# A change to a kernel

A Trainium2 kernel in raw Bass. Each change is traced through the code before it is run; then its result is given, and at the end why.

## The inputs

From the reference program:

~~~python
D_MODEL = 1024
BATCH = 1
SEQ = 1024
DEPTH = 2
DEC_BATCH = 1
DEC_SEQ = 256
PAST_LEN = 128
N_MIXERS = 2
N_ATTN_LAYERS = (DEPTH + 1) // 2
N_SSM_LAYERS = DEPTH // 2
GROUP_PATTERNS = ((128, 1), (512, 4), (2048, 16))
N_ATT_GROUPS = len(GROUP_PATTERNS)
HEADS_PER_GROUP = 16
HEAD_DIM = 64
ATT_WIDTH = HEADS_PER_GROUP * HEAD_DIM
ATT_IN_COLS = N_ATT_GROUPS * 3 * ATT_WIDTH + ATT_WIDTH
ROPE_THETA = 10000.0
SSM_WIDTH = D_MODEL
SSM_GROUP = 16
SSM_GROUPS = SSM_WIDTH // SSM_GROUP
SSM_STATE = 64
SSM_CHUNK = 128
DT_MIN = 0.001
DT_MAX = 0.1
NORM_EPS = 1e-6
kernel_name = "hybrid_dilated_attn_s5_encoder"
~~~

The reference program's inputs, by name, type and shape:

~~~text
x_prompt: float32 [1, 1024, 1024]
x_sample: float32 [1, 256, 1024]
attn_norm: float32 [1, 1024]
attn_w_in: float32 [1, 1024, 10240]
attn_w_out: float32 [1, 1024, 1024]
ssm_norm: float32 [1, 1024]
ssm_w_in: float32 [1, 1024, 2048]
ssm_a_re: float32 [1, 2, 64, 64]
ssm_a_im: float32 [1, 2, 64, 64]
ssm_log_step: float32 [1, 2, 64]
ssm_b_re: float32 [1, 2, 64, 64, 16]
ssm_b_im: float32 [1, 2, 64, 64, 16]
ssm_c_re: float32 [1, 2, 64, 16, 64]
ssm_c_im: float32 [1, 2, 64, 16, 64]
ssm_d: float32 [1, 1024]
ssm_w_glu: float32 [1, 1024, 1024]
ssm_b_glu: float32 [1, 1024]
ssm_w_out: float32 [1, 1024, 1024]
final_norm: float32 [1024]
~~~

## The kernel

This version passes the check below. Parts that the changes do not touch are left out, as marked.

~~~python
import math
from contextlib import ExitStack, contextmanager
import concourse.bass as bass
from concourse import mybir
F32 = mybir.dt.float32
F32R = mybir.dt.float32r
ALU = mybir.AluOpType
ACT = mybir.ActivationFunctionType
AX = mybir.AxisListType
P = 128
D = 1024
KT = D // P
PROMPT, SAMPLE = 1024, 256
TOK = PROMPT + SAMPLE
TILES = TOK // P
PT = PROMPT // P
GROUPS = 3
HEADS = 16
# ... lines 19 to 25 left out
CHUNKS = ((0, 512), (512, 512), (1024, 256))
BIG = 1e30
SG, SC, SS = 64, 16, 64
L = 8
NC = TOK // L
PC, SCH = PROMPT // L, SAMPLE // L
GB = 8
NB = SG // GB
SCOLS = NC + 2
TWO_PI = 6.283185307179586
POWER_TASKS = 2 * NB
# ... lines 37 to 60 left out
    first = len(value_blocks(g)) - 2
# ... lines 62 to 70 left out
    return own + [(PROMPT, P), (PROMPT + P, P)]
# ... lines 72 to 77 stand in the diff
        return self.ctx.enter_context(self.nc.sbuf_tensor(f"{self.stage}_{name}", shape, dt))
# ... lines 79 to 93 stand in the diff
    pe.matmul(out, lh, rl, start=False, stop=False)
    return pe.matmul(out, ll, rh, start=False, stop=last)
# ... lines 96 to 107 left out
    hi, lo = hT
# ... lines 109 to 113 left out
        g = m.sb("gain", [P, D])
        ident = m.sb("ident", [P, P])
# ... lines 116 to 120 left out
        const_in = m.sem("const_in")
        x_in = [m.sem(f"x_in{b}") for b in range(2)]
        squared, rooted, inverted = m.sem("squared"), m.sem("rooted"), m.sem("inverted")
        normed, turned, hi_out, lo_out = m.sem("normed"), m.sem("turned"), m.sem("hi_out"), m.sem("lo_out")
        block = ctx.enter_context(m.block())
        @block.sync
        def _(sp):
            sp.dma_start(g[:], gain).then_inc(const_in, 16)
            sp.dma_start(ident[:], ident_d).then_inc(const_in, 16)
            for i in range(TILES):
                if i >= 2:
                    sp.wait_ge(normed, i - 1)
                sp.dma_start(xt[:, i % 2], x[i * P:(i + 1) * P, :]).then_inc(x_in[i % 2], 16)
# ... lines 134 to 177 left out
        def _(pe):
            pe.wait_ge(const_in, 32)
            for i in range(TILES):
                pe.wait_ge(normed, i + 1)
                for h in range(2):
                    if i >= 2:
                        pe.wait_ge(lo_out, 2 * (i - 2) + h + 1)
                    for k in range(4):
                        last = pe.transpose(banks[:, 2 * (i % 2) + h, k * P:(k + 1) * P],
                                            hn[:, i % 2, (4 * h + k) * P:(4 * h + k + 1) * P], ident[:])
                    last.then_inc(turned, 1)
# ... lines 189 to 193 left out
K_TILE, Q_TILE, V_TILE = range(3)
def chunk_slot(c):
    return (CHUNK_MMS * (c + 1) - 1) // PER_SLOT
def attend_stage(nc, w_att, tables, masks_d, ident_d, hT, o_scratch, st_scratch, ab_d, seeds, placed_d):
    with ExitStack() as ctx:
        m = Mem(nc, ctx, "att")
        raw = m.sb("raw", [P, 2, KT, P])
        wh = m.sb("wh", [P, 3, KT, P], F32R)
        wl = m.sb("wl", [P, 3, KT, P], F32R)
        rope = m.sb("rope", [P, 2, TOK])
        mask = m.sb("mask", [P, MASK_COLS])
        ident = m.sb("ident", [P, P])
# ... lines 206 to 218 left out
        st = m.sb("stats", [P, TILES, HEADS, 2])
        pj = m.ps("pj", [P, 3, 512])
# ... lines 221 to 223 left out
        const_in = m.sem("const_in")
        raw_in = [m.sem(f"raw_in{b}") for b in range(2)]
        w_hi, w_lo = m.sem("w_hi"), m.sem("w_lo")
# ... lines 227 to 229 left out
        scored, masked, expd, turned, turn_out, summed, o_out = (
            m.sem(n) for n in ("scored", "masked", "expd", "turned", "turn_out", "summed", "o_out"))
# ... lines 232 to 234 left out
        block = ctx.enter_context(m.block())
# ... lines 236 to 246 left out
        def _(sp):
            def raw_load(n):
                if n >= 2:
                    sp.wait_ge(w_hi, n - 1)
                    sp.wait_ge(w_lo, n - 1)
                sp.dma_start(raw[:, n % 2], w_att[n // 3, n % 3]).then_inc(raw_in[n % 2], 16)
# ... lines 253 to 275 left out
            def load_seed(task):
                kind, b = divmod(task, NB)
                if task >= 1:
                    sp.wait_ge(pool_step, POWER_END[task - 1])
                    kind1, b1 = divmod(task - 1, NB)
                    sp.dma_start(placed_d[kind1][b1], place[:].rearrange("p r g t c -> p r g (t c)"))\
                      .then_inc(place_stored, 16)
                if task < POWER_TASKS:
                    sp.dma_start(seed[:], seeds[kind][:, :, b * GB:(b + 1) * GB]).then_inc(seed_in, 16)
# ... lines 285 to 298 left out
            for att, proj in steps():
                if proj is not None and proj + 1 < UNITS:
# ... lines 301 to 314 stand in the diff
            sp.wait_ge(place_stored, 16 * POWER_TASKS)
            sp.wait_ge(o_stored, 16 * 3 * UNITS)
            sp.wait_ge(st_stored, 16 * 3 * GROUPS)
# ... lines 318 to 577 left out
def combine_stage(nc, w_z, ident_d, hT, o_scratch, st_scratch, y_scratch, placed_f, f_scratch):
    W = 512
    NH = W // HD
# ... lines 581 to 587 stand in the diff
        ft = m.sb("ft", [P, 4, 2, P])
        wh = m.sb("wh", [P, 2, KT, W], F32R)
        wl = m.sb("wl", [P, 2, KT, W], F32R)
        st = m.sb("stats", [P, TILES, GROUPS, HEADS, 2])
# ... lines 592 to 596 left out
        ident = m.sb("ident", [P, P])
# ... lines 598 to 601 left out
        zb = m.ps("z", [P, 2, 512])
# ... lines 603 to 609 stand in the diff
        w_hi, w_lo, z_done, gated, turned, yt_out, shares, exps, mul, mul2, y_done = (
            m.sem(n) for n in ("w_hi", "w_lo", "z_done", "gated", "turned", "yt_out", "shares", "exps", "mul",
                               "mul2", "y_done"))
        block = ctx.enter_context(m.block())
        def heads(half):
# ... lines 615 to 624 stand in the diff
                    sp.wait_ge(y_done, n - 1)
                for g in range(GROUPS):
                    sp.dma_start(o[:, n % 2, g], o_scratch[g][i * P:(i + 1) * P, W * half:W * half + W])\
                      .then_inc(o_in[n % 2], 16)
            for k in range(2 * KT):
# ... lines 630 to 637 stand in the diff
                if n - 2 < FT:
# ... lines 639 to 651 left out
            for b in range(2):
# ... lines 653 to 662 stand in the diff
                if n < STEPS:
                    act.wait_ge(z_done, n + 1)
# ... lines 665 to 670 stand in the diff
                        act.wait_ge(yt_stored[(n - 1) % 2], 16 * ((n - 1) // 2))
                    act.copy(yt[:, (n - 1) % 2], tb[:, (n - 1) % 2]).then_inc(yt_out, 1)
                if 1 <= n <= FT:
# ... lines 674 to 676 left out
                    for h in range(2):
                        act.copy(ft[:, 2 * h:2 * h + 2], fb[:, h].rearrange("p (g r n) -> p g r n", g=2, r=2))\
# ... lines 679 to 688 stand in the diff
            dve.tensor_tensor(total[:], top[:], st[:, :, 2, :, 0], ALU.min).then_inc(shares, 1)
# ... lines 690 to 707 left out
            for n in range(STEPS):
# ... lines 709 to 718 left out
                dve.tensor_tensor(o[:, n % 2, 0], o[:, n % 2, 0], o[:, n % 2, 2], ALU.add).then_inc(mul, 1)
                dve.wait_ge(mul, 4 * n + 4)
                dve.wait_ge(gated, n + 1)
# ... lines 722 to 727 stand in the diff
            for n in range(STEPS):
                half, i = divmod(n, TILES)
                pool.wait_ge(o_in[n % 2], 48 * (n // 2 + 1))
                v = o[:, n % 2, 2].rearrange("p (h d) -> p h d", d=HD)
                w = share[:, 2, i, heads(half)].unsqueeze(2).to_broadcast([P, NH, HD])
# ... lines 733 to 739 stand in the diff
                    if n >= 2:
                        pe.wait_ge(gated, n - 1)
                    for k in range(KT):
                        if i == 0:
                            pe.wait_ge(w_lo, KT * half + k + 1)
                        tok = slice(i * P, (i + 1) * P)
                        last = split_products(pe, zb[:, n % 2], (hT[0][:, k, tok], hT[1][:, k, tok]),
# ... lines 747 to 752 stand in the diff
# ... lines 753 to 756 left out
                if 1 <= n <= FT:
# ... lines 758 to 760 left out
# ... lines 761 to 773 stand in the diff
        xr = m.sb("x", [P, 2, D])
        s = m.sb("sum", [P, 2, D])
        hn = m.sb("hn", [P, 2, D])
        junk = m.sb("junk", [P, D])
        g = m.sb("gain", [P, D])
        eps = m.sb("eps", [P, 1])
        ss, rms = (m.sb(n, [P, TILES]) for n in ("sumsq", "rms"))
# ... lines 781 to 790 stand in the diff
# ... lines 791 to 793 left out
# ... lines 794 to 802 stand in the diff
                    sp.wait_ge(added, i - 1)
# ... lines 804 to 815 stand in the diff
                if res_out is not None:
                    sp.wait_ge(added, i + 1)
                    sp.dma_start(res_out[i * P:(i + 1) * P, :], s[:, i % 2]).then_inc(s_stored[i % 2], 16)
# ... lines 819 to 829 left out
        def _(act):
            def tile_hi(i):
                act.wait_ge(y_in[i % 2], 16 * (i // 2 + 1))
                if i >= 2:
# ... lines 834 to 842 stand in the diff
                if i >= 1:
                    act.wait_ge(squared, i)
                act.activation(junk[:], s[:, i % 2], ACT.Square, accum_out=ss[:, i:i + 1]).then_inc(squared, 1)
# ... lines 846 to 858 left out
        def _(dve):
            def tile_lo(i):
                dve.wait_ge(y_hi, i + 1)
# ... lines 862 to 870 stand in the diff
                dve.wait_ge(summed, i + 1)
                dve.wait_ge(x_in[i % 2], 16 * (i // 2 + 1))
# ... lines 873 to 883 left out
                if i >= 2:
                    if turning:
                        dve.wait_ge(turned, 2 * (i - 1))
                    else:
# ... lines 888 to 905 stand in the diff
                                                  (wh[:, k, cols], wl[:, k, cols]), k == 0, k == KT - 1)
# ... lines 907 to 912 stand in the diff
# ... lines 913 to 934 left out
        const_in = m.sem("const_in")
        v, finished, stored = m.sem("vector_steps"), m.sem("finished"), m.sem("stored")
# ... lines 937 to 949 left out
            def _(sp):
                for dst, src in ((are[:], "a_re"), (aim[:], "a_im"), (ls[:], "log_step"), (br[:], "b_re"), (bi[:], "b_im"),
                                 (cc[:, 0], "c_re"), (cc[:, 1], "c_im")):
                    sp.dma_start(dst, a[src]).then_inc(const_in, 16)
                sp.wait_ge(finished, 1)
                sp.dma_start(ab_scratch, small[:, 11:13]).then_inc(stored, 16)
                sp.dma_start(bb_scratch, bb[:]).then_inc(stored, 16)
                sp.dma_start(c0_scratch, cc[:]).then_inc(stored, 16)
                sp.dma_start(decay_scratch, dec[:]).then_inc(stored, 16)
                sp.wait_ge(stored, 64)
# ... lines 960 to 1038 left out
                dve.tensor_copy(dec[:, :, 1, 1], im).then_inc(finished, 1)
# ... lines 1040 to 1046 stand in the diff
    with ExitStack() as ctx:
        m = Mem(nc, ctx, "front")
        hh = m.sb("hh", [P, KT, TOK], F32R)
        hl = m.sb("hl", [P, KT, TOK], F32R)
        raw = m.sb("raw", [P, 2, KT, P])
        wh = m.sb("wh", [P, 2, KT, P], F32R)
        wl = m.sb("wl", [P, 2, KT, P], F32R)
        ot = m.sb("ot", [P, TOK])
        ub = m.sb("ub", [P, GB * NC])
        fm = m.sb("f", [P, 2, QG * 2 * P])
# ... lines 1057 to 1062 stand in the diff
        kk = fm[0:SC, 1, 0:QG * TAPS * SC].rearrange("p (g n) -> p g n", g=QG)
        bk, ck = (ub[:, j * 2 * QG * SC:(j + 1) * 2 * QG * SC].rearrange("p (r g c) -> p r g c", r=2, g=QG)
                  for j in range(2))
        sk = ub[0:SC, 4 * QG * SC:5 * QG * SC].rearrange("p (g c) -> p g c", g=QG)
# ... lines 1067 to 1072 stand in the diff
                                                                         "dec_in", "step"))
        k_in, k_done, k_out, k_skip, k_stored = (m.sem(n) for n in ("k_in", "k_done", "k_out", "k_skip", "k_stored"))
        block = ctx.enter_context(m.block())
# ... lines 1076 to 1093 stand in the diff
                    sp.wait_ge(k_skip, q)
                b, h = divmod(q, 2)
                g = slice(QG * q, QG * q + QG)
                sp.dma_start(ek, e_scratch[b, :, :, QG * h:QG * h + QG]).then_inc(k_in, 16)
# ... lines 1098 to 1157 stand in the diff
                        act.copy(dst, src.rearrange("p (n s) -> p n s", s=L)).then_inc(out, 1)
                    else:
                        act.activation(ot[:, lo:lo + cnt], src, ACT.Silu).then_inc(out, 1)
                    q = kernels_after(n, c)
# ... lines 1162 to 1168 stand in the diff
                                 [:, :, 0:(L - 1) * SC]).then_inc(k_out, 1)
                if 1 <= n <= NB:
                    for g in range(GB * (n - 1), GB * n):
                        act.wait_ge(left, g + 1)
                        src = part(g, slice(0, 64))
                        act.copy(st[0:64, g, :, 1:1 + PC], src[:, :, 0:PC]).then_inc(fwd, 1)
                        act.copy(st[0:64, g, :, PC + 2:SCOLS], src[:, :, PC:NC]).then_inc(fwd, 1)
        @block.gpsimd
# ... lines 1177 to 1184 stand in the diff
                    w_split(n + 1)
                for c in range(len(CHUNKS)):
                    q = kernels_after(n, c)
                    if q is not None:
                        pool.wait_ge(k_out, 2 * (q + 1))
                        tap0 = kk[:, :, (L - 1) * SC:L * SC]
                        pool.tensor_tensor(tap0, tap0, sk, ALU.add).then_inc(k_skip, 1)
        @block.vector
        def _(dve):
# ... lines 1194 to 1200 stand in the diff
                dve.tensor_copy(st[64:128, g, :, 1:1 + PC], src[:, :, 0:PC][:, :, ::-1]).then_inc(bwd, 1)
                dve.tensor_copy(st[64:128, g, :, PC + 2:SCOLS], src[:, :, PC:NC][:, :, ::-1]).then_inc(bwd, 1)
# ... lines 1203 to 1220 left out
                dve.tensor_tensor(cur, cur, b, ALU.add).then_inc(step, 1)
# ... lines 1222 to 1228 stand in the diff
                        pe.wait_ge(f_in[j // QG], 16 * (b + 1))
# ... lines 1230 to 1256 left out
            for n in range(NT):
                pe.wait_ge(w_lo, n + 1)
                for c, (lo, cnt) in enumerate(CHUNKS):
# ... lines 1260 to 1267 left out
                    last.then_inc(done, 1)
                    if kernels_after(n, c) is not None:
# ... lines 1270 to 1276 stand in the diff
        mm = m.sb("m", [P, 2, GB, P])
        e = m.sb("e", [P, 2, 2, GB, L * SC])
        en = m.sb("entering", [P, 2, 4, 2, NC])
        yb = m.sb("y", [P, 2, GB, NC])
        py = m.ps("y_ps", [P, 4, 512])
        w_in = [m.sem(f"w_in{b}") for b in range(2)]
        stored = [m.sem(f"stored{b}") for b in range(2)]
        fwd, bwd, done, out = (m.sem(n) for n in ("fwd", "bwd", "done", "out"))
        with m.block() as block:
            @block.sync
            def _(sp):
# ... lines 1288 to 1300 stand in the diff
                for b in range(NB):
                    if b + 2 < NB:
# ... lines 1303 to 1310 left out
            def _(pool):
                for q in range(SG // 4):
                    if q >= 2:
                        pool.wait_ge(done, 4 * (q - 1))
                    g = slice(4 * q, 4 * q + 4)
                    pool.tensor_copy(en[0:64, q % 2, :, :, 0:PC], st[0:64, g, :, 0:PC]).then_inc(fwd, 1)
                    pool.tensor_copy(en[0:64, q % 2, :, :, PC:NC], st[0:64, g, :, PC + 1:SCOLS - 1]).then_inc(fwd, 1)
            @block.vector
            def _(dve):
                for q in range(SG // 4):
                    if q >= 2:
                        dve.wait_ge(done, 4 * (q - 1))
                    g = slice(4 * q, 4 * q + 4)
                    dve.tensor_copy(en[64:128, q % 2, :, :, 0:PC], st[64:128, g, :, 0:PC][:, :, :, ::-1])\
                       .then_inc(bwd, 1)
                    dve.tensor_copy(en[64:128, q % 2, :, :, PC:NC], st[64:128, g, :, PC + 1:SCOLS - 1][:, :, :, ::-1])\
                       .then_inc(bwd, 1)
            @block.scalar
            def _(act):
                for g in range(SG):
                    b = g // GB
# ... lines 1332 to 1344 stand in the diff
                    pe.matmul(o, mm[:, b % 2, j], u[:, b % 2, j], start=True, stop=False)
                    if g % 4 == 0:
                        pe.wait_ge(fwd, 2 * (g // 4 + 1))
                        pe.wait_ge(bwd, 2 * (g // 4 + 1))
                    for ri in range(2):
# ... lines 1350 to 1356 stand in the diff
        gl = m.sb("gl", [P, KT, TOK], F32R)
# ... lines 1358 to 1363 stand in the diff
        sg = m.sb("sg", [P, TOK])
# ... lines 1365 to 1384 stand in the diff
                sp.wait_ge(mul, 3 * (n + 1))
                sp.dma_start(dest[:, :, n].rearrange("i p t -> p i t"), sg[:].rearrange("p (i t) -> p i t", t=P))\
                  .then_inc(stored, 16)
                if n + 1 < KT:
                    sp.dma_start(z[:], z_scratch[n + 1]).then_inc(z_in, 16)
            sp.wait_ge(stored, 16 * KT)
        @block.scalar
        def _(act):
            act.wait_ge(raw_in, 16)
# ... lines 1394 to 1407 stand in the diff
                        act.wait_ge(stored, 16 * n)
                    act.activation(sg[:, lo:lo + cnt], pj[:, n % 2, c, 0:cnt], ACT.Sigmoid, bias=bias[:, n:n + 1])\
# ... lines 1410 to 1414 left out
        def _(dve):
            dve.wait_ge(w_hi, 1)
# ... lines 1417 to 1423 stand in the diff
                    dve.tensor_tensor(wl[:], raw[:], f(wh[:]), ALU.subtract).then_inc(w_lo, 1)
                dve.wait_ge(z_in, 16 * (n + 1))
                if n == 0:
                    dve.wait_ge(lo_, KT)
                else:
                    dve.wait_ge(mul, 3 * n)
                dve.tensor_tensor(ge[:], f(gh[:, n]), f(gl[:, n]), ALU.add).then_inc(mul, 1)
                dve.wait_ge(sig, 3 * (n + 1))
                dve.wait_ge(mul, 3 * n + 1)
# ... lines 1433 to 1453 stand in the diff
        o_scratch = [dram(f"o_scratch{g}", [TOK, D]) for g in range(GROUPS)]
        st_scratch = [dram(f"st_scratch{g}", [TOK, 2 * HEADS]) for g in range(GROUPS)]
        y_scratch = dram("y_scratch", [TILES, P, KT, P])
        x1_scratch = dram("x1_scratch", [TOK, D])
# ... lines 1458 to 1461 left out
        decay_scratch = dram("decay_scratch", [P, SG, 2, 2])
# ... lines 1463 to 1470 stand in the diff
        parameter_stage(nc, a, ab_scratch, bb_scratch, c0_scratch, decay_scratch)
        with ExitStack() as held:
            hT = tuple(held.enter_context(nc.sbuf_tensor(n, [P, KT, TOK], F32R)) for n in ("hT_hi", "hT_lo"))
# ... lines 1474 to 1477 left out
        out_stage(nc, "mix", y_scratch, a["w_out"], a["x"], a["ssm_norm"], x1_scratch, h2_scratch, a["ident"])
# ... lines 1479 to 1488 stand in the diff
    def per_state(v):
# ... lines 1490 to 1493 left out
    w_in = x["attn_w_in"][0]
# ... lines 1495 to 1508 left out
        "w_glu": tiles(x["ssm_w_glu"][0], P),
        "w_out2": tiles(x["ssm_w_out"][0], D)[0],
# ... lines 1511 to 1536 left out
~~~

## The check

Each version is built for the chip and then run in the instruction-level simulator with its race detector on. The run must end, and the outputs must be finite and agree with the reference within bounds. A version can fail by a data race, a semaphore race, a deadlock, NaN or inf, wrong values, a read of memory that it has not written, or a refusal by the build. The simulator fills memory that was never written with NaN and refuses most reads of bytes that still belong to an earlier tile. The race detector takes semaphore waits and drains, with what follows from them, as order. Queue order serves between TensorE's matmuls and transposes, except in the row-tile case below; on another engine it does not order a compute instruction's write after an earlier compute instruction's read, whatever the distance. It also counts as data races, when nothing orders them, two engines on one PSUM bank and 32-partition quadrant, reads included; two matmuls from different row tiles of one tiling mode into one bank and quadrant; and two Pool instructions in which different Q7 cores both read or both write the same 16 partitions, the cores being counted from each operand's start partition. A wait on an engine's compute instruction covers its earlier compute instructions. Most reads of SBUF or PSUM bytes last written under another tensor's name are refused, padding included.

## Change 1, to the kernel above

~~~diff
--- before.py
+++ after.py
@@ -72,6 +72,7 @@
 def f(ap):
     return ap.bitcast(F32)
 class Mem:
+    zeroed = []
     def __init__(self, nc, ctx, stage):
         self.nc, self.ctx, self.stage, self.sems = nc, ctx, stage, []
     def sb(self, name, shape, dt=F32):
@@ -79,15 +80,21 @@
     def ps(self, name, shape):
         return self.ctx.enter_context(self.nc.psum_tensor(f"{self.stage}_{name}", shape, F32))
     def sem(self, name):
-        self.sems.append(self.ctx.enter_context(self.nc.semaphore(f"{self.stage}_{name}")))
+        self.sems.append(self.nc.alloc_semaphore(f"{self.stage}_{name}"))
         return self.sems[-1]
     @contextmanager
     def block(self):
-        with self.nc.Block() as block:
+        with self.nc.Block(no_gpsimd_drain=True) as block:
             yield block
-        for sem in self.sems:
-            self.nc.gpsimd.sem_clear(sem)
-        self.nc.all_engine_barrier()
+        for sem in Mem.zeroed:
+            self.nc.release_semaphore(sem)
+        numbers = sorted(sem.num for sem in self.sems)
+        first = numbers[0]
+        for a, b in zip(numbers, numbers[1:] + [None]):
+            if b != a + 1:
+                self.nc.gpsimd.sem_clear(range(first, a + 1))
+                first = b
+        Mem.zeroed = self.sems
 def split_products(pe, out, lhs, rhs, first, last):
     (lh, ll), (rh, rl) = lhs, rhs
     pe.matmul(out, lh, rh, start=first, stop=False)
@@ -301,14 +308,14 @@
                     raw_load(3 * (proj + 1) + K_TILE)
                 if proj is None:
                     break
-                if proj <= POWER_TASKS:
-                    load_seed(proj)
                 if proj + 1 < UNITS:
                     raw_load(3 * (proj + 1) + Q_TILE)
                 swap(proj, K_TILE)
                 if proj + 1 < UNITS:
                     raw_load(3 * (proj + 1) + V_TILE)
                 swap(proj, Q_TILE)
+                if proj <= POWER_TASKS:
+                    load_seed(proj)
                 if att is not None:
                     store(att)
             store(UNITS - 1)
@@ -581,7 +588,7 @@
     STEPS = 2 * TILES
     with ExitStack() as ctx:
         m = Mem(nc, ctx, "comb")
-        RAW = 4
+        RAW = 8
         FT = 2 * NB
         raw = m.sb("raw", [P, RAW, W])
         fpre = m.sb("fpre", [P, 2, 4, P])
@@ -603,7 +610,7 @@
         tb = m.ps("turn", [P, 2, 512])
         fb = m.ps("f_turn", [P, 2, 512])
         const_in = m.sem("const_in")
-        raw_in = [m.sem(f"raw_in{b}") for b in range(4)]
+        raw_in = [m.sem(f"raw_in{b}") for b in range(RAW)]
         fpre_in, f_turned, f_out, f_stored = (m.sem(n) for n in ("fpre_in", "f_turned", "f_out", "f_stored"))
         o_in = [m.sem(f"o_in{b}") for b in range(2)]
         yt_stored = [m.sem(f"yt_stored{b}") for b in range(2)]
@@ -615,10 +622,6 @@
             return slice(NH * half, NH * half + NH)
         @block.sync
         def _(sp):
-            sp.dma_start(ident[:], ident_d).then_inc(const_in, 16)
-            for g in range(GROUPS):
-                sp.dma_start(st[:, :, g].rearrange("p i h s -> p i (h s)"),
-                             st_scratch[g].rearrange("(i p) c -> p i c", p=P)).then_inc(const_in, 16)
             def o_load(n):
                 half, i = divmod(n, TILES)
                 if n >= 2:
@@ -630,8 +633,13 @@
                 if k >= RAW:
                     sp.wait_ge(w_lo, k - RAW + 1)
                 sp.dma_start(raw[:, k % RAW], w_z[k // KT, :, k % KT]).then_inc(raw_in[k % RAW], 16)
-                if k < 2:
-                    o_load(k)
+                if k == KT - 1:
+                    sp.dma_start(ident[:], ident_d).then_inc(const_in, 16)
+                    for g in range(GROUPS):
+                        sp.dma_start(st[:, :, g].rearrange("p i h s -> p i (h s)"),
+                                     st_scratch[g].rearrange("(i p) c -> p i c", p=P)).then_inc(const_in, 16)
+                    o_load(0)
+                    o_load(1)
             for n in range(2, STEPS + 2):
                 if n < STEPS:
                     o_load(n)
@@ -653,10 +661,11 @@
                 sp.wait_ge(yt_stored[b], 16 * STEPS // 2)
         @block.scalar
         def _(act):
-            act.wait_ge(const_in, 64)
-            for k in range(2 * KT):
+            def w_split(k):
                 act.wait_ge(raw_in[k % RAW], 16 * (k // RAW + 1))
                 act.copy(wh[:, k // KT, k % KT], raw[:, k % RAW]).then_inc(w_hi, 1)
+            for k in range(KT):
+                w_split(k)
             act.wait_ge(shares, 3 + GROUPS)
             act.activation(part[:], share[:], ACT.Exp).then_inc(exps, 1)
             for n in range(STEPS + 1):
@@ -665,6 +674,8 @@
                     if n >= 2:
                         act.wait_ge(y_done, n - 1)
                     act.activation(gate[:, n % 2], zb[:, n % 2], ACT.Silu).then_inc(gated, 1)
+                if n < KT:
+                    w_split(KT + n)
                 if n >= 1:
                     act.wait_ge(turned, n)
                     if n >= 3:
@@ -679,10 +690,12 @@
                            .then_inc(f_out, 1)
         @block.vector
         def _(dve):
-            for k in range(2 * KT):
+            def w_split(k):
                 dve.wait_ge(w_hi, k + 1)
                 dve.tensor_tensor(wl[:, k // KT, k % KT], raw[:, k % RAW], f(wh[:, k // KT, k % KT]), ALU.subtract)\
                    .then_inc(w_lo, 1)
+            for k in range(KT):
+                w_split(k)
             dve.wait_ge(const_in, 64)
             dve.tensor_tensor(top[:], st[:, :, 0, :, 0], st[:, :, 1, :, 0], ALU.min).then_inc(shares, 1)
             dve.wait_ge(shares, 1)
@@ -722,6 +735,8 @@
                 if n >= 2:
                     dve.wait_ge(turned, n - 1)
                 dve.tensor_tensor(y[:, n % 2], o[:, n % 2, 0], gate[:, n % 2], ALU.mult).then_inc(y_done, 1)
+                if n < KT:
+                    w_split(KT + n)
         @block.gpsimd
         def _(pool):
             pool.wait_ge(shares, 6 + 3 * GROUPS)
@@ -733,7 +748,6 @@
                 pool.tensor_tensor(v, v, w, ALU.mult).then_inc(mul2, 1)
         @block.tensor
         def _(pe):
-            pe.wait_ge(const_in, 64)
             for n in range(STEPS + 1):
                 if n < STEPS:
                     half, i = divmod(n, TILES)
@@ -747,6 +761,8 @@
                                               (wh[:, half, k], wl[:, half, k]), k == 0, k == KT - 1)
                     last.then_inc(z_done, 1)
                 if n >= 1:
+                    if n == 1:
+                        pe.wait_ge(const_in, 64)
                     pe.wait_ge(y_done, n)
                     if n >= 3:
                         pe.wait_ge(yt_out, n - 2)
@@ -761,13 +777,18 @@
                     for j in range(8):
                         last = pe.transpose(fb[:, j // 4, (j % 4) * P:(j % 4 + 1) * P], fpre[:, j % 2, j // 2], ident[:])
                     last.then_inc(f_turned, 1)
-def out_stage(nc, name, src, w_d, res, gain, res_out, dest, ident_d):
+def out_stage(nc, name, src, w_d, res, gain, res_out, dest, ident_d, split_w=None):
     with ExitStack() as ctx:
         m = Mem(nc, ctx, name)
         turning = ident_d is not None
-        raw = m.sb("raw", [P, 2, D])
-        wh = m.sb("wh", [P, KT, D], F32R)
-        wl = m.sb("wl", [P, KT, D], F32R)
+        if split_w is None:
+            raw = m.sb("raw", [P, KT, D])
+            wh = m.sb("wh", [P, KT, D], F32R)
+            wl = m.sb("wl", [P, KT, D], F32R)
+            raw_in = [m.sem(f"raw_in{k}") for k in range(KT)]
+            w_hi, w_lo = m.sem("w_hi"), [m.sem(f"w_lo{b}") for b in range(2)]
+        else:
+            wh, wl = split_w
         yt = m.sb("yt", [P, 2, KT, P])
         yh = m.sb("yh", [P, 2, KT, P], F32R)
         yl = m.sb("yl", [P, 2, KT, P], F32R)
@@ -781,10 +802,10 @@
         rinv = m.sb("rinv", [P, 6, TILES])
         ob = m.ps("out", [P, 2, 2, 512])
         const_in = m.sem("const_in")
-        raw_in, y_in, x_in, s_stored, d_stored = ([m.sem(f"{n}{b}") for b in range(2)] for n in
-                                                 ("raw_in", "y_in", "x_in", "s_stored", "d_stored"))
-        w_hi, w_lo, y_hi, y_lo, summed, added, squared, rooted, inverted, normed = (
-            m.sem(n) for n in ("w_hi", "w_lo", "y_hi", "y_lo", "summed", "added", "squared", "rooted", "inverted",
+        y_in, x_in, s_stored, d_stored = ([m.sem(f"{n}{b}") for b in range(2)] for n in
+                                                 ("y_in", "x_in", "s_stored", "d_stored"))
+        y_hi, y_lo, summed, added, squared, rooted, inverted, normed = (
+            m.sem(n) for n in ("y_hi", "y_lo", "summed", "added", "squared", "rooted", "inverted",
                                "normed"))
         if turning:
             ident = m.sb("ident", [P, P])
@@ -794,9 +815,6 @@
         block = ctx.enter_context(m.block())
         @block.sync
         def _(sp):
-            sp.dma_start(g[:], gain).then_inc(const_in, 16)
-            if turning:
-                sp.dma_start(ident[:], ident_d).then_inc(const_in, 16)
             def tile_load(i):
                 if i >= 2:
                     sp.wait_ge(y_lo, i - 1)
@@ -804,12 +822,13 @@
                 sp.dma_start(yt[:, i % 2], src[i]).then_inc(y_in[i % 2], 16)
                 sp.dma_start(xr[:, i % 2], res[i * P:(i + 1) * P, :]).then_inc(x_in[i % 2], 16)
             tile_load(0)
-            for k in range(KT):
-                if k >= 2:
-                    sp.wait_ge(w_hi, k - 1)
-                    sp.wait_ge(w_lo, k - 1)
-                sp.dma_start(raw[:, k % 2], w_d[:, k]).then_inc(raw_in[k % 2], 16)
+            if split_w is None:
+                for k in range(KT):
+                    sp.dma_start(raw[:, k], w_d[:, k]).then_inc(raw_in[k], 16)
             tile_load(1)
+            sp.dma_start(g[:], gain).then_inc(const_in, 16)
+            if turning:
+                sp.dma_start(ident[:], ident_d).then_inc(const_in, 16)
             for i in range(TILES):
                 if i + 2 < TILES:
                     tile_load(i + 2)
@@ -834,9 +853,10 @@
                     act.wait_ge(summed, i - 1)
                 act.copy(yh[:, i % 2], yt[:, i % 2]).then_inc(y_hi, 1)
             tile_hi(0)
-            for k in range(KT):
-                act.wait_ge(raw_in[k % 2], 16 * (k // 2 + 1))
-                act.copy(wh[:, k], raw[:, k % 2]).then_inc(w_hi, 1)
+            if split_w is None:
+                for k in range(KT):
+                    act.wait_ge(raw_in[k], 16)
+                    act.copy(wh[:, k], raw[:, k]).then_inc(w_hi, 1)
             tile_hi(1)
             for i in range(TILES):
                 act.wait_ge(added, i + 1)
@@ -862,9 +882,10 @@
                 dve.tensor_tensor(yl[:, i % 2], yt[:, i % 2], f(yh[:, i % 2]), ALU.subtract).then_inc(y_lo, 1)
             dve.memset(eps[:], EPS).then_inc(inverted, 1)
             tile_lo(0)
-            for k in range(KT):
-                dve.wait_ge(w_hi, k + 1)
-                dve.tensor_tensor(wl[:, k], raw[:, k % 2], f(wh[:, k]), ALU.subtract).then_inc(w_lo, 1)
+            if split_w is None:
+                for k in range(0, KT, 2):
+                    dve.wait_ge(w_hi, k + 1)
+                    dve.tensor_tensor(wl[:, k], raw[:, k], f(wh[:, k]), ALU.subtract).then_inc(w_lo[0], 1)
             tile_lo(1)
             dve.wait_ge(const_in, 32 if turning else 16)
             for i in range(TILES):
@@ -888,18 +909,22 @@
                         dve.wait_ge(d_stored[i % 2], 16 * (i // 2))
                 dve.scalar_tensor_tensor(out=hn[:, i % 2], in0=s[:, i % 2], scalar=rinv[:, 0, i:i + 1], in1=g[:],
                                          op0=ALU.mult, op1=ALU.mult).then_inc(normed, 1)
+        if split_w is None:
+            @block.gpsimd
+            def _(pool):
+                for k in range(1, KT, 2):
+                    pool.wait_ge(w_hi, k + 1)
+                    pool.tensor_tensor(wl[:, k], raw[:, k], f(wh[:, k]), ALU.subtract).then_inc(w_lo[1], 1)
         @block.tensor
         def _(pe):
-            if turning:
-                pe.wait_ge(const_in, 32)
             for i in range(TILES + 1):
                 if i < TILES:
                     pe.wait_ge(y_lo, i + 1)
                     if i >= 2:
                         pe.wait_ge(added, i - 1)
                     for k in range(KT):
-                        if i == 0:
-                            pe.wait_ge(w_lo, k + 1)
+                        if i == 0 and split_w is None:
+                            pe.wait_ge(w_lo[k % 2], k // 2 + 1)
                         for h in range(2):
                             cols = slice(512 * h, 512 * h + 512)
                             last = split_products(pe, ob[:, i % 2, h], (yh[:, i % 2, k], yl[:, i % 2, k]),
@@ -907,6 +932,8 @@
                     last.then_inc(summed, 1)
                 if turning and i >= 1:
                     j = i - 1
+                    if j == 0:
+                        pe.wait_ge(const_in, 32)
                     pe.wait_ge(normed, j + 1)
                     for h in range(2):
                         if j >= 2:
@@ -1040,7 +1067,7 @@
 QG = 4
 TAPS = 2 * L - 1
 def ssm_front_stage(nc, w_d, h_scratch, skip_d, f_scratch, e_scratch, bb_scratch, c0_scratch, decay_scratch,
-                    u_scratch, z_scratch, kernel_scratch, st):
+                    u_scratch, z_scratch, m_scratch, st):
     NT = 2 * KT
     KERNEL_TILE = NB + 1
     HALVES = SG // QG
@@ -1057,6 +1084,7 @@
         dec = m.sb("decay", [P, SG, 2, 2])
         t1 = m.sb("t1", [P, SG, 2, 2])
         t2 = m.sb("t2", [P, SG, 2, 2])
+        hraw = st[:].rearrange("p g r n -> p (g r n)")[:, 0:TILES * D].rearrange("p (i k t) -> p i k t", i=TILES, k=KT)
         u = ub[:].rearrange("p (g n) -> p g n", g=GB)
         fh = fm[:].rearrange("p b (g r n) -> p b g r n", g=QG, r=2)
         ek = fm[:, 0].rearrange("p (r g n) -> p r g n", r=2, g=QG)
@@ -1067,6 +1095,7 @@
         pj = m.ps("pj", [P, 3, 512])
         ps = m.ps("states_ps", [P, 4, 512])
         raw_in, f_in = ([m.sem(f"{n}{b}") for b in range(2)] for n in ("raw_in", "f_in"))
+        h_in = [m.sem(f"h_in{i}") for i in range(TILES)]
         h_hi, h_lo, w_hi, w_lo, done, out, stored = (m.sem(n) for n in ("h_hi", "h_lo", "w_hi", "w_lo", "done", "out",
                                                                         "stored"))
         u_in, left, fwd, bwd, zeroed, dec_in, step = (m.sem(n) for n in ("u_in", "left", "fwd", "bwd", "zeroed",
@@ -1076,18 +1105,12 @@
         def kernels_after(n, c):
             q = len(CHUNKS) * (n - KERNEL_TILE) + c
             return q if 0 <= q < HALVES else None
-        def w_piece(n):
-            return 0 if n == 0 else TILES + n
         @block.sync
         def _(sp):
-            def raw_load(piece, src):
-                if piece >= 2:
-                    last = piece - 2
-                    if last == 0 or last > TILES:
-                        sp.wait_ge(w_lo, 1 if last == 0 else last - TILES + 1)
-                    else:
-                        sp.wait_ge(h_lo, last)
-                sp.dma_start(raw[:, piece % 2], src).then_inc(raw_in[piece % 2], 16)
+            def w_load(n):
+                if n >= 2:
+                    sp.wait_ge(w_lo, n - 1)
+                sp.dma_start(raw[:, n % 2], w_d[n]).then_inc(raw_in[n % 2], 16)
             def kernel_load(q):
                 if q >= 1:
                     sp.wait_ge(k_done, q)
@@ -1098,60 +1121,61 @@
                 sp.dma_start(bk, bb_scratch[:, :, g]).then_inc(k_in, 16)
                 sp.dma_start(ck, c0_scratch[:, :, g]).then_inc(k_in, 16)
                 sp.dma_start(sk, skip_d[:, g]).then_inc(k_in, 16)
-            raw_load(0, w_d[0])
+            w_load(0)
             for i in range(TILES):
-                raw_load(1 + i, h_scratch[i])
-            raw_load(w_piece(1), w_d[1])
+                sp.dma_start(hraw[:, i], h_scratch[i]).then_inc(h_in[i], 16)
+            w_load(1)
             sp.dma_start(dec[:], decay_scratch).then_inc(dec_in, 16)
             for n in range(NT):
                 if n + 2 < NT:
-                    raw_load(w_piece(n + 2), w_d[n + 2])
+                    w_load(n + 2)
                 for c in range(len(CHUNKS)):
                     q = kernels_after(n, c)
                     if q is not None:
                         sp.wait_ge(k_skip, q + 1)
-                        sp.dma_start(kernel_scratch[:, QG * q:QG * q + QG], kk).then_inc(k_stored, 16)
+                        for s in range(L):
+                            sp.dma_start(m_scratch[s * SC:(s + 1) * SC, QG * q:QG * q + QG],
+                                         kk[:, :, (L - 1 - s) * SC:(2 * L - 1 - s) * SC]).then_inc(k_stored, 16)
                         if q + 1 < HALVES:
                             kernel_load(q + 1)
                 sp.wait_ge(out, 3 * (n + 1))
                 if n < NB:
-                    sp.dma_start(u_scratch[n], ot[:].rearrange("p (s n) -> p s n", s=L)).then_inc(stored, 16)
+                    for j in range(GB):
+                        sp.dma_start(u_scratch[n, :, :, j].rearrange("s c n -> c s n"),
+                                     ot[j * SC:(j + 1) * SC].rearrange("p (s n) -> p s n", s=L)).then_inc(stored, 16)
                     for h in range(2):
                         if n >= 1:
                             sp.wait_ge(left, GB * (n - 1) + QG * (h + 1))
                         sp.dma_start(fh[:, h], f_scratch[n, :, QG * h:QG * h + QG]).then_inc(f_in[h], 16)
-                    sp.wait_ge(stored, 16 * (n + 1))
-                    for s in range(L):
-                        sp.dma_start(u[s * SC:(s + 1) * SC], u_scratch[n, :, s].rearrange("(g c) n -> c g n", c=SC))\
-                          .then_inc(u_in, 16)
+                    sp.wait_ge(stored, 16 * GB * (n + 1))
+                    sp.dma_start(u, u_scratch[n].rearrange("s c g n -> (s c) g n")).then_inc(u_in, 16)
                 else:
                     sp.dma_start(z_scratch[n - KT], ot[:]).then_inc(stored, 16)
                 if n == NB:
                     sp.wait_ge(left, SG)
                     kernel_load(0)
-            sp.wait_ge(stored, 16 * NT)
-            sp.wait_ge(k_stored, 16 * HALVES)
+            sp.wait_ge(stored, 16 * (GB * NB + NT - NB))
+            sp.wait_ge(k_stored, 16 * L * HALVES)
         def part(g, rows):
             return ps[rows, g % 4, 0:2 * NC].rearrange("p (r n) -> p r n", r=2)
         @block.scalar
         def _(act):
             def w_split(n):
-                piece = w_piece(n)
-                act.wait_ge(raw_in[piece % 2], 16 * (piece // 2 + 1))
+                act.wait_ge(raw_in[n % 2], 16 * (n // 2 + 1))
                 if n >= 2:
                     act.wait_ge(done, 3 * (n - 1))
-                act.copy(wh[:, n % 2], raw[:, piece % 2]).then_inc(w_hi, 1)
+                act.copy(wh[:, n % 2], raw[:, n % 2]).then_inc(w_hi, 1)
             w_split(0)
             for i in range(TILES):
-                act.wait_ge(raw_in[(i + 1) % 2], 16 * ((i + 1) // 2 + 1))
-                act.copy(hh[:, :, i * P:(i + 1) * P], raw[:, (i + 1) % 2]).then_inc(h_hi, 1)
+                act.wait_ge(h_in[i], 16)
+                act.copy(hh[:, :, i * P:(i + 1) * P], hraw[:, i]).then_inc(h_hi, 1)
             for n in range(NT):
                 if n + 1 < NT:
                     w_split(n + 1)
                 for c, (lo, cnt) in enumerate(CHUNKS):
                     act.wait_ge(done, 3 * n + c + 1)
                     if n >= 1 and c == 0:
-                        act.wait_ge(stored, 16 * n)
+                        act.wait_ge(stored, 16 * (GB * min(n, NB) + max(n - NB, 0)))
                     src = pj[:, c, 0:cnt]
                     if n < NB:
                         dst = ot[:].rearrange("p (s n) -> p n s", s=L)[:, lo // L:(lo + cnt) // L]
@@ -1162,7 +1186,7 @@
                     if q is not None:
                         act.wait_ge(k_done, q + 1)
                         if q >= 1:
-                            act.wait_ge(k_stored, 16 * q)
+                            act.wait_ge(k_stored, 16 * L * q)
                         act.copy(kk[:, :, (L - 1) * SC:], ps[0:SC, 0].rearrange("p (g n) -> p g n", g=QG))\
                            .then_inc(k_out, 1)
                         act.copy(kk[:, :, 0:(L - 1) * SC], ps[0:SC, 1].rearrange("p (g n) -> p g n", g=QG)
@@ -1177,8 +1201,9 @@
         def _(pool):
             def w_split(n):
                 pool.wait_ge(w_hi, n + 1)
-                pool.tensor_tensor(wl[:, n % 2], raw[:, w_piece(n) % 2], f(wh[:, n % 2]), ALU.subtract).then_inc(w_lo, 1)
+                pool.tensor_tensor(wl[:, n % 2], raw[:, n % 2], f(wh[:, n % 2]), ALU.subtract).then_inc(w_lo, 1)
             w_split(0)
+            pool.wait_ge(h_lo, TILES)
             pool.memset(st[:, :, :, 0:PC + 2:PC + 1], 0.0).then_inc(zeroed, 1)
             for n in range(NT):
                 if n + 1 < NT:
@@ -1194,7 +1219,7 @@
             for i in range(TILES):
                 dve.wait_ge(h_hi, i + 1)
                 cols = slice(i * P, (i + 1) * P)
-                dve.tensor_tensor(hl[:, :, cols], raw[:, (i + 1) % 2], f(hh[:, :, cols]), ALU.subtract).then_inc(h_lo, 1)
+                dve.tensor_tensor(hl[:, :, cols], hraw[:, i], f(hh[:, :, cols]), ALU.subtract).then_inc(h_lo, 1)
             for g in range(SG):
                 dve.wait_ge(left, g + 1)
                 src = part(g, slice(64, 128))
@@ -1222,7 +1247,7 @@
         @block.tensor
         def _(pe):
             def leaving(b):
-                pe.wait_ge(u_in, 16 * L * (b + 1))
+                pe.wait_ge(u_in, 16 * (b + 1))
                 for j in range(GB):
                     g = GB * b + j
                     if j % QG == 0:
@@ -1270,7 +1295,7 @@
                         kernels(kernels_after(n, c))
                 if 1 <= n <= NB:
                     leaving(n - 1)
-def ssm_back_stage(nc, u_scratch, e_scratch, kernel_scratch, st, y_scratch):
+def ssm_back_stage(nc, u_scratch, e_scratch, m_scratch, st, y_scratch):
     with ExitStack() as ctx:
         m = Mem(nc, ctx, "back")
         u = m.sb("u", [P, 2, GB, NC])
@@ -1288,13 +1313,8 @@
                 def w_load(b):
                     if b >= 2:
                         sp.wait_ge(done, GB * (b - 1))
-                    for s in range(L):
-                        rows = slice(s * SC, (s + 1) * SC)
-                        sp.dma_start(mm[rows, b % 2], kernel_scratch[:, b * GB:(b + 1) * GB,
-                                                                     (L - 1 - s) * SC:(2 * L - 1 - s) * SC])\
-                          .then_inc(w_in[b % 2], 16)
-                        sp.dma_start(u[rows, b % 2], u_scratch[b, :, s].rearrange("(g c) n -> c g n", c=SC))\
-                          .then_inc(w_in[b % 2], 16)
+                    sp.dma_start(u[:, b % 2], u_scratch[b].rearrange("s c g n -> (s c) g n")).then_inc(w_in[b % 2], 16)
+                    sp.dma_start(mm[:, b % 2], m_scratch[:, b * GB:(b + 1) * GB]).then_inc(w_in[b % 2], 16)
                     sp.dma_start(e[:, b % 2], e_scratch[b]).then_inc(w_in[b % 2], 16)
                 w_load(0)
                 w_load(1)
@@ -1332,13 +1352,13 @@
                     act.wait_ge(done, g + 1)
                     if b >= 2 and g % GB == 0:
                         act.wait_ge(stored[b % 2], 16 * L * (b // 2))
-                    act.copy(yb[:, b % 2, g % GB], py[:, g % 4, 0:NC]).then_inc(out, 1)
+                    act.activation(yb[:, b % 2, g % GB], py[:, g % 4, 0:NC], ACT.Gelu_apprx_tanh).then_inc(out, 1)
             @block.tensor
             def _(pe):
                 for g in range(SG):
                     b, j = divmod(g, GB)
                     if j == 0:
-                        pe.wait_ge(w_in[b % 2], 16 * (2 * L + 1) * (b // 2 + 1))
+                        pe.wait_ge(w_in[b % 2], 48 * (b // 2 + 1))
                     if g >= 4:
                         pe.wait_ge(out, g - 3)
                     o = py[:, g % 4, 0:NC]
@@ -1350,7 +1370,7 @@
                         last = pe.matmul(o, e[:, b % 2, ri, j], en[:, (g // 4) % 2, g % 4, ri],
                                          start=False, stop=(ri == 1))
                     last.then_inc(done, 1)
-def glu_stage(nc, w_d, bias_d, y_scratch, z_scratch, dest):
+def glu_stage(nc, w_d, bias_d, y_scratch, z_scratch, dest, next_w, next_hl):
     with ExitStack() as ctx:
         m = Mem(nc, ctx, "glu")
         gh = m.sb("gh", [P, KT, TOK], F32R)
@@ -1358,6 +1378,7 @@
         yb = m.sb("y", [P, 2, L, NC])
         ge = m.sb("gelu", [P, TOK])
         raw = m.sb("raw", [P, KT, P])
+        nraw = m.sb("nraw", [P, D])
         wh = m.sb("wh", [P, KT, P], F32R)
         wl = m.sb("wl", [P, KT, P], F32R)
         bias = m.sb("bias", [P, KT])
@@ -1365,20 +1386,24 @@
         z = m.sb("z", [P, TOK])
         pj = m.ps("pj", [P, 2, 3, 512])
         const_in, raw_in, z_in = m.sem("const_in"), m.sem("raw_in"), m.sem("z_in")
+        next_in, next_hi, next_lo = m.sem("next_in"), m.sem("next_hi"), m.sem("next_lo")
         y_in = [m.sem(f"y_in{b}") for b in range(2)]
-        act_g, hi, lo_, w_hi, w_lo, done, sig, mul, stored = (
-            m.sem(n) for n in ("act_g", "hi", "lo", "w_hi", "w_lo", "done", "sig", "mul", "stored"))
+        hi, lo_, w_hi, w_lo, done, sig, mul, stored = (
+            m.sem(n) for n in ("hi", "lo", "w_hi", "w_lo", "done", "sig", "mul", "stored"))
         block = ctx.enter_context(m.block())
         @block.sync
         def _(sp):
             sp.dma_start(bias[:], bias_d).then_inc(const_in, 16)
             sp.dma_start(raw[:], w_d[0]).then_inc(raw_in, 16)
-            sp.dma_start(z[:], z_scratch[0]).then_inc(z_in, 16)
             for b in range(NB):
                 if b >= 2:
-                    sp.wait_ge(act_g, b - 1)
+                    sp.wait_ge(lo_, b - 1)
                 sp.dma_start(yb[:, b % 2], y_scratch[b]).then_inc(y_in[b % 2], 16)
+            sp.dma_start(z[:], z_scratch[0]).then_inc(z_in, 16)
             for n in range(KT):
+                if n >= 1:
+                    sp.wait_ge(next_lo, n)
+                sp.dma_start(nraw[:], next_w[:, n]).then_inc(next_in, 16)
                 if n + 1 < KT:
                     sp.wait_ge(w_lo, n + 1)
                     sp.dma_start(raw[:], w_d[n + 1]).then_inc(raw_in, 16)
@@ -1394,14 +1419,11 @@
             act.copy(wh[:], raw[:]).then_inc(w_hi, 1)
             for b in range(NB):
                 act.wait_ge(y_in[b % 2], 16 * (b // 2 + 1))
-                if b >= 1:
-                    act.wait_ge(lo_, b)
-                act.activation(ge[:].rearrange("p (n t) -> p t n", t=L), yb[:, b % 2], ACT.Gelu_apprx_tanh)\
-                   .then_inc(act_g, 1)
-                act.wait_ge(act_g, b + 1)
-                act.copy(gh[:, b], ge[:]).then_inc(hi, 1)
+                act.copy(gh[:, b].rearrange("p (n t) -> p t n", t=L), yb[:, b % 2]).then_inc(hi, 1)
             act.wait_ge(const_in, 16)
             for n in range(KT):
+                act.wait_ge(next_in, 16 * (n + 1))
+                act.copy(next_hl[0][:, n], nraw[:]).then_inc(next_hi, 1)
                 for c, (lo, cnt) in enumerate(CHUNKS):
                     act.wait_ge(done, 3 * n + c + 1)
                     if n >= 1:
@@ -1417,7 +1439,8 @@
             dve.tensor_tensor(wl[:], raw[:], f(wh[:]), ALU.subtract).then_inc(w_lo, 1)
             for b in range(NB):
                 dve.wait_ge(hi, b + 1)
-                dve.tensor_tensor(gl[:, b], ge[:], f(gh[:, b]), ALU.subtract).then_inc(lo_, 1)
+                dve.tensor_tensor(gl[:, b].rearrange("p (n t) -> p t n", t=L), yb[:, b % 2],
+                                  f(gh[:, b]).rearrange("p (n t) -> p t n", t=L), ALU.subtract).then_inc(lo_, 1)
             for n in range(KT):
                 if n + 1 < KT:
                     dve.wait_ge(w_hi, n + 2)
@@ -1433,21 +1456,35 @@
                 dve.tensor_tensor(ge[:], ge[:], z[:], ALU.mult).then_inc(mul, 1)
                 dve.wait_ge(mul, 3 * n + 2)
                 dve.tensor_tensor(sg[:], sg[:], ge[:], ALU.mult).then_inc(mul, 1)
+        @block.gpsimd
+        def _(pool):
+            for n in range(KT):
+                pool.wait_ge(next_hi, n + 1)
+                pool.tensor_tensor(next_hl[1][:, n], nraw[:], f(next_hl[0][:, n]), ALU.subtract).then_inc(next_lo, 1)
+            pool.wait_ge(next_lo, KT)
         @block.tensor
         def _(pe):
-            for n in range(KT):
+            def product(n, c, k):
+                lo, cnt = CHUNKS[c]
+                cols = slice(lo, lo + cnt)
+                last = split_products(pe, pj[:, n % 2, c, 0:cnt], (wh[:, k], wl[:, k]),
+                                      (gh[:, k, cols], gl[:, k, cols]), k == 0, k == KT - 1)
+                if k == KT - 1:
+                    last.then_inc(done, 1)
+            pe.wait_ge(w_lo, 1)
+            for k in range(KT):
+                pe.wait_ge(lo_, k + 1)
+                for c in range(len(CHUNKS)):
+                    product(0, c, k)
+            for n in range(1, KT):
                 pe.wait_ge(w_lo, n + 1)
-                for c, (lo, cnt) in enumerate(CHUNKS):
+                for c in range(len(CHUNKS)):
                     if n >= 2:
                         pe.wait_ge(sig, 3 * (n - 2) + c + 1)
-                    cols = slice(lo, lo + cnt)
                     for k in range(KT):
-                        if n == 0:
-                            pe.wait_ge(lo_, k + 1)
-                        last = split_products(pe, pj[:, n % 2, c, 0:cnt], (wh[:, k], wl[:, k]),
-                                              (gh[:, k, cols], gl[:, k, cols]), k == 0, k == KT - 1)
-                    last.then_inc(done, 1)
+                        product(n, c, k)
 def build(nc, a, y_out):
+    Mem.zeroed = []
     with ExitStack() as ctx:
         def dram(name, shape):
             return nc.dram_tensor(name, shape, F32, kind="Internal").ap()
@@ -1463,8 +1500,8 @@
         placed_f = dram("placed_f", [NB, P, 2, GB, L * SC])
         f_scratch = dram("f_scratch", [NB, P, GB, 2, P])
         e_scratch = dram("e_scratch", [NB, P, 2, GB, L * SC])
-        kernel_scratch = dram("kernel_scratch", [SC, SG, TAPS * SC])
-        u_scratch = dram("u_scratch", [NB, P, L, NC])
+        m_scratch = dram("m_scratch", [P, SG, P])
+        u_scratch = dram("u_scratch", [NB, L, SC, GB, NC])
         ys_scratch = dram("ys_scratch", [NB, P, L, NC])
         z_scratch = dram("z_scratch", [KT, P, TOK])
         y2_scratch = dram("y2_scratch", [TILES, P, KT, P])
@@ -1479,10 +1516,12 @@
         with ExitStack() as held:
             st = held.enter_context(nc.sbuf_tensor("states", [P, SG, 2, SCOLS], F32))
             ssm_front_stage(nc, a["w_ssm"], h2_scratch, a["skip"], f_scratch, e_scratch, bb_scratch, c0_scratch,
-                            decay_scratch, u_scratch, z_scratch, kernel_scratch, st)
-            ssm_back_stage(nc, u_scratch, e_scratch, kernel_scratch, st, ys_scratch)
-        glu_stage(nc, a["w_glu"], a["b_glu"], ys_scratch, z_scratch, y2_scratch)
-        out_stage(nc, "final", y2_scratch, a["w_out2"], x1_scratch, a["final_norm"], None, y_out, None)
+                            decay_scratch, u_scratch, z_scratch, m_scratch, st)
+            ssm_back_stage(nc, u_scratch, e_scratch, m_scratch, st, ys_scratch)
+        with ExitStack() as held:
+            w_out2 = tuple(held.enter_context(nc.sbuf_tensor(n, [P, KT, D], F32R)) for n in ("w_out2_hi", "w_out2_lo"))
+            glu_stage(nc, a["w_glu"], a["b_glu"], ys_scratch, z_scratch, y2_scratch, a["w_out2"], w_out2)
+            out_stage(nc, "final", y2_scratch, None, x1_scratch, a["final_norm"], None, y_out, None, w_out2)
 def lay_out(np, x):
     def tiles(w, n):
         return np.ascontiguousarray(w.reshape(KT, P, -1, n).transpose(2, 1, 0, 3))
~~~

### Trace

1. Hunks in order.
- Mem: semaphores come from `alloc_semaphore`; blocks use `no_gpsimd_drain=True`; each stage's numbers are cleared by ranges and released one stage later; the barrier after the clear is removed.
- attend: `load_seed(proj)` moves after both swaps.
- comb: RAW becomes 8, ident/stats/o loads move to k = 7, and the second half's splits move into the step loop on ACT and DVE. The `const_in` waits of ACT and PE go; PE gets one at n = 1.
- out: raw has 8 slots, with one `raw_in` each; `w_lo` becomes two semaphores; Pool splits odd k; an optional ready-made `split_w`; const loads come later.
- front: hidden tiles land in `hraw`, a view of `st`; w pieces are renumbered; u_scratch and m_scratch get new layouts and new counts.
- back: three loads per batch, gelu on evacuation.
- glu: gelu removed; `next_w` is split through `nraw`; the product order for n = 0 changes.
- build: `w_out2` is held over glu and final.

2. Semaphore recycling. Could a cleared number be incremented before its clear? Stage N's sems are cleared on Pool after block N. Stage N+1's were allocated while `Mem.zeroed` still held stage N's, so they are other numbers. `release_semaphore` for stage N runs after block N+1 has closed, by which time Pool has passed its clear and joined that block's end. Range loop: numbers 5,6,9 clear range(5,7), then range(9,10) through the `None` sentinel. Two stages' worth of sems (front has about 33) stay below the 256 on the core, of which some are reserved.

3. Without Pool's drain, is Pool's last work covered by another engine before the block ends? comb: `mul2` feeds DVE's combination (its wait is among left-out lines). mix: the fourth `w_lo[1]` is awaited by PE at k = 7. front: `sp.wait_ge(k_skip, q + 1)` reaches 16. back: PE waits for `fwd` 32. glu: `pool.wait_ge(next_lo, KT)`. attend: for the powers, task 16 of `load_seed` waits for `POWER_END[15]`. The norm and parameter stages' Pool parts, if any, are left out.

4. attend: can the later seed load starve something? SP's swaps for proj depend on weights already loaded, and `load_seed` depends on Pool's previous task. Whether Pool stands between weight splits and rope is in left-out lines. The printed lines show no cycle.

5. comb space: hT 81920, raw 16384, fpre 4096, ft 4096, wh and wl 65536, st 3840, ident 512. The left-out tiles, judged from use, are: o 12288, y/gate/yt 12288, small statistics about 5760. This is about 206720 bytes, against about 208 KiB; some 6 KiB remain.

6. comb order. SP loads k = 0..7 freely, then 64 counts of const, o 0 and o 1; k = 8 waits `w_lo` 1, k = 15 waits 8. DVE produces those eight before its const wait, so SP gets through. Slot 0's reload follows DVE's subtraction, which itself followed ACT's copy. ACT at n = 0: z_done 1, gated 1, then `w_split(8)` on raw_in[0] ≥ 32. DVE at n = 0 takes gated 1, emits y_done 1, then waits `w_hi` 9: already on ACT's path, before ACT's `turned` wait at n = 1. Middle, n = 7: pieces 15 on both. PE at n = 10 (half 1) wants `w_lo` 9..16, all emitted by n = 7. No loop closes.
Removed const waits: ACT's printed reads of statistics go through `shares`; PE first touches ident at n = 1, after the new wait.

7. out/mix. PE at k = 0 waits w_lo[0] ≥ 1, k = 1 waits w_lo[1] ≥ 1, k = 7 waits w_lo[1] ≥ 4. DVE does 0,2,4,6 and Pool 1,3,5,7: 4 each. Each split waits `w_hi` k+1. Pool reads and writes SBUF only, and the F32R output has the form Pool already uses in front. raw is never overwritten. Space is about 161 KiB. const_in 32 is awaited by PE at j = 0, before the first transpose, and by DVE before g.

8. front, `hraw`. st has 64·2·162 = 20736 elements, the view 10240: inside. Each tile's ACT read follows `h_in[i]` 16, DVE's follows `h_hi`. Who overwrites these bytes? Pool's memset follows `pool.wait_ge(h_lo, TILES)`. ACT's and DVE's state writes follow `left` ≥ 1; that needs u_in, stored, out ≥ 3, so done for the last chunk. PE's wait on h_lo is in left-out lines, but chunk 2 reads hl's last tile, so the passing order needs it. A WAR on ACT itself is thereby ordered through `h_hi`, DVE and PE, not by queue.
Do memset columns 0 and 129 meet state columns 1..128 and 130..161? They are disjoint.

9. front, w pieces. Load n ≥ 2 into raw[n%2] waits w_lo n-1, the split of n-2. ACT waits 16·(n//2+1), then done 3(n-1). At n = 15: raw_in[1] 128, eighth load. Pool waits for h_lo only after `w_split(0)`; h tiles need no Pool work, so there is no loop.

10. front, u. `u_scratch[n, :, :, j]` is [8,16,160], turned to [16,8,160], matching `ot[j*SC:(j+1)*SC]`. Eight stores give 128 per n < 8; SP waits 128(n+1), then loads [(s c), g, n] = [128,8,160], row s·16+c as before. u's overwrite follows left 8n. ACT's reuse of ot: n = 1 waits 128, n = 8 waits 1024, n = 9 waits 1040; last SP wait 16·72 = 1152 = 1024 + 8·16. Every wait takes the full sum issued, so no partial increments can meet it.

11. front, kernels. For s, kk columns (7-s)·16 to (15-s)·16 are 128 wide, going to rows s·16: the slice the old back stage loaded into `mm[rows]`. ACT rewrites kk at q after 128q; final 2048 = 16·8·16. Pool's tap0 addition is before the stores by k_skip.

12. back. Three DMAs make 48 per batch; batch b waits 48(b//2+1); the reload waits done 8(b-1). Shapes [128,8,160] and [128,8,128] fit u and mm. Gelu is elementwise, so doing it before the store instead of after changes no value; ACT may read PSUM.

13. glu activations. gh[:, b] viewed as [P,8,160] takes yb, and gl subtracts in the same view: the old ge layout. yb's reload waits `lo_` b-1, which covers DVE and, through `hi`, ACT. ge is now DVE's alone, first written after `lo_` 8.

14. glu, next weights: is there a cycle? SP n waits next_lo n, whose ACT half is at the top of iteration n-1. ACT n waits next_in 16(n+1), which SP issues after mul 3n and the store of n-1. mul 3n needs sig 3n from ACT n-1 and `w_hi` n+1; SP n-1 loaded that raw piece before waiting on mul. At n = 0 no `next_lo` is awaited; at n = 7 there is no raw load. The remaining ACT split lines are left out, yet fit this order. nraw is reused after Pool's subtraction.

15. glu PE at n = 0 interleaves three accumulation groups. The Trainium skill's PSUM page says a first matmul clears written-bits of its own 2 KiB bank; c = 0,1,2 are three separate banks, so none clears another's. done rises in c order at k = 7. Space is about 121 + 64 KiB.

16. final: wh/wl were written in glu under the held names; `next_lo` 8 covers ACT's halves, and the block's end stands before PE reads. `w_hi`, raw and `w_d` are untouched with `split_w` set.

17. No fault followed from any step. The riskiest new access is hraw over st, closed by `pool.wait_ge(h_lo, TILES)` and, for the state writes, by `left`. What remains is the unseen Pool work under the missing drain and the moved seed load. Forecast: the version should pass.

Verdict before the run: it passes the check (chance of passing: 85 in 100).

### Result

The version passed the check.

## Why change 1 passed

A near version failed with a semaphore race:

~~~text
SemaphoreRace: SP (I-22229) waits for semaphore $201 front_h_in0 >= 16, which can be met by SP (I-22225) (incremented it to 16) and also by SP (I-22227) (incremented it to 32): on hardware the wait may pass after either.
~~~

From that version to this one:

~~~diff
--- before.py
+++ after.py
@@ -1095,5 +1095,6 @@
         pj = m.ps("pj", [P, 3, 512])
         ps = m.ps("states_ps", [P, 4, 512])
-        raw_in, f_in, h_in = ([m.sem(f"{n}{b}") for b in range(2)] for n in ("raw_in", "f_in", "h_in"))
+        raw_in, f_in = ([m.sem(f"{n}{b}") for b in range(2)] for n in ("raw_in", "f_in"))
+        h_in = [m.sem(f"h_in{i}") for i in range(TILES)]
         h_hi, h_lo, w_hi, w_lo, done, out, stored = (m.sem(n) for n in ("h_hi", "h_lo", "w_hi", "w_lo", "done", "out",
                                                                         "stored"))
@@ -1123,7 +1124,5 @@
             w_load(0)
             for i in range(TILES):
-                sp.dma_start(hraw[:, i], h_scratch[i]).then_inc(h_in[i % 2], 16)
-                if i >= 2:
-                    sp.wait_ge(h_in[i % 2], 16 * (i // 2))
+                sp.dma_start(hraw[:, i], h_scratch[i]).then_inc(h_in[i], 16)
             w_load(1)
             sp.dma_start(dec[:], decay_scratch).then_inc(dec_in, 16)
@@ -1169,5 +1168,5 @@
             w_split(0)
             for i in range(TILES):
-                act.wait_ge(h_in[i % 2], 16 * (i // 2 + 1))
+                act.wait_ge(h_in[i], 16)
                 act.copy(hh[:, :, i * P:(i + 1) * P], hraw[:, i]).then_inc(h_hi, 1)
             for n in range(NT):
@@ -1463,4 +1462,5 @@
                 pool.wait_ge(next_hi, n + 1)
                 pool.tensor_tensor(next_hl[1][:, n], nraw[:], f(next_hl[0][:, n]), ALU.subtract).then_inc(next_lo, 1)
+            pool.wait_ge(next_lo, KT)
         @block.tensor
         def _(pe):
~~~

The easiest place to break was the new load of hidden tiles. SP issues ten transfers in a row, `sp.dma_start(hraw[:, i], h_scratch[i]).then_inc(h_in[i], 16)`, with nothing between them. `h_in = [m.sem(f"h_in{i}") for i in range(TILES)]` gives each its own semaphore, so ACT's `act.wait_ge(h_in[i], 16)` can be met only by tile i's transfer.

The near version used two semaphores by `i % 2`. At i = 2 SP had issued tiles 0 and 2 on `front_h_in0` before waiting for 16 there. The message names exactly that: the wait can be met by I-22225 (to 16) and also by I-22227 (to 32). The wait stood after the second issue, so it ordered nothing between the two.

The deciding rule is in the message, and the Trainium skill's DMA page agrees: transfers in flight need their own semaphores where a wait counts only some of them, because engine completions of a later one can fill an earlier one's count.

The tile bytes inside `st` stay safe too: `pool.wait_ge(h_lo, TILES)` precedes the memset, and the state writes wait on `left`.

The trace in hindsight. The forecast was right. Step 8 decided it: "Each tile's ACT read follows `h_in[i]` 16", with all 10240 view elements inside the 20736 of `st`. Step 10 made the same kind of check for `stored`: its last wait is 1152 = 1024 + 128. Steps 3, 4, 6, 8 and 14 rested partly on left-out lines, and step 5 judged some comb tiles from use. The build settles the comb space; in the simulator, the pass settles the moved seed load and the Pool work left without a drain, but neither of these two on the chip.

To carry over. When a change issues several DMAs without waiting for one another, check that no two in flight increment the same semaphore unless the wait takes their full sum; a wait for less, placed after the second issue, comes too late.
